# Start phase of the first block: input loads moved to one DMA queue, idle-time matmuls added on TensorE, small preparatory operations reordered

A Trainium2 kernel in Tile, reviewed for correctness before it was run.

## The reference

~~~python
import math
import jax
import jax.numpy as jnp
from jax import lax
import numpy as np
D_MODEL = 1024
BATCH = 1
SEQ = 256
DEPTH = 2
GRID_W = 64
CTX_LEN = 256
EPS = 1e-6
NEG_INF = -1e30
N_MOD = 6
D_FF = 4 * D_MODEL
ROPE_BASE = 10000.0
HY_WIDTH = D_MODEL // 2
HY_SHORT = 3
HY_EMB = 33
HY_BANDS = (HY_EMB - 1) // 2
HY_HIDDEN = 64
HY_TARGET = 1e-2
HY_FAST_PCT = 0.3
HY_SLOW_PCT = 1.5
HY_MIN_DECAY = -math.log(HY_TARGET) / HY_SLOW_PCT
HY_MAX_DECAY = -math.log(HY_TARGET) / HY_FAST_PCT
ATT_HEADS = 8
ATT_KV_HEADS = 2
ATT_GROUP = ATT_HEADS // ATT_KV_HEADS
HEAD_DIM = 64
ATT_WIDTH = ATT_HEADS * HEAD_DIM
KV_WIDTH = ATT_KV_HEADS * HEAD_DIM
WINDOW = 128
BLOCK = 128
EV_IN = 3 * HY_WIDTH + ATT_WIDTH + 2 * KV_WIDTH
EV_OUT = HY_WIDTH + ATT_WIDTH
RET_HEADS = 4
RET_DK = D_MODEL // RET_HEADS
RET_DV = 2 * RET_DK
RET_CHUNK = 128
RET_QK = RET_HEADS * RET_DK
RET_V = RET_HEADS * RET_DV
OD_IN = 2 * RET_QK + 3 * RET_V
OD_OUT = RET_V
N_EVEN = (DEPTH + 1) // 2
N_ODD = DEPTH // 2
kernel_name = 'hybrid_hyena_swa_retention_dit'
def rms_norm(x, g):
    xf = x.astype(jnp.float32)
    y = xf * lax.rsqrt(jnp.mean(xf * xf, axis=-1, keepdims=True) + EPS)
    return (y * g.astype(jnp.float32)).astype(x.dtype)
def modulate(h, shift, scale):
    return h * (1 + scale) + shift
def sq_relu_mlp(h, w1, w2):
    return jnp.square(jax.nn.relu(h @ w1)) @ w2
def rotate_half(x, cos, sin):
    x1, x2 = jnp.split(x, 2, axis=-1)
    return jnp.concatenate([x1 * cos - x2 * sin, x2 * cos + x1 * sin], axis=-1)
def rope_2d(x, pos_row, pos_col):
    half, quarter = HEAD_DIM // 2, HEAD_DIM // 4
    inv = ROPE_BASE ** (-jnp.arange(quarter, dtype=jnp.float32) / quarter)
    parts = []
    for xa, pos in ((x[..., :half], pos_row), (x[..., half:], pos_col)):
        ang = pos[:, None] * inv[None, :]
        parts.append(rotate_half(xa, jnp.cos(ang)[:, None, :].astype(x.dtype), jnp.sin(ang)[:, None, :].astype(x.dtype)))
    return jnp.concatenate(parts, axis=-1)
def rope_1d(x, pos):
    inv = ROPE_BASE ** (-jnp.linspace(0.0, 1.0, RET_DK // 2, dtype=jnp.float32))
    ang = pos[:, None] * inv[None, :]
    return rotate_half(x, jnp.cos(ang), jnp.sin(ang))
def short_conv(u, w, b):
    L = u.shape[1]
    up = jnp.pad(u, ((0, 0), (1, 1), (0, 0)))
    return up[:, :L] * w[0] + up[:, 1:L + 1] * w[1] + up[:, 2:] * w[2] + b
def hyena_filter_freq(L, w1, b1, w2, b2, w3, freq, decay):
    f32 = jnp.float32
    t = (jnp.arange(L, dtype=f32) / L)[:, None]
    bands = jnp.linspace(1e-4, HY_BANDS - 1, HY_BANDS, dtype=f32)
    ang = 2.0 * math.pi * t * bands[None, :]
    z = jnp.concatenate([t, jnp.cos(ang), -jnp.sin(ang)], axis=-1)
    fr = freq.astype(f32)
    hid = jnp.sin(fr * (z @ w1.astype(f32) + b1.astype(f32)))
    hid = jnp.sin(fr * (hid @ w2.astype(f32) + b2.astype(f32)))
    h = (hid @ w3.astype(f32)).reshape(L, 2, HY_WIDTH)
    h = h * jnp.exp(-t[:, :, None] * jnp.abs(decay.astype(f32))[None])
    h_pos, h_neg = h[:, 0], h[1:, 1]
    norm = jnp.sqrt(jnp.sum(h_pos * h_pos, axis=0) + jnp.sum(h_neg * h_neg, axis=0))
    h_circ = jnp.concatenate([h_pos, jnp.zeros((1, HY_WIDTH), f32), h_neg[::-1]], axis=0) / norm
    return jnp.fft.rfft(h_circ, axis=0)
def hyena(u, conv_w, conv_b, bias, filt):
    L = u.shape[1]
    x0, x1, v = jnp.split(short_conv(u, conv_w, conv_b), 3, axis=-1)
    z = v * x1
    hf = hyena_filter_freq(L, *filt)
    zf = jnp.fft.rfft(z.astype(jnp.float32), n=2 * L, axis=1)
    y = jnp.fft.irfft(zf * hf[None], n=2 * L, axis=1)[:, :L].astype(z.dtype)
    return x0 * (y + z * bias)
def softmax_with_sink(s, sink):
    col = jnp.broadcast_to(sink, s.shape[:-1] + (1,))
    return jax.nn.softmax(jnp.concatenate([s, col], axis=-1), axis=-1)[..., :-1]
def latent_window_attention(q, k, v, k_c, v_c, sink):
    B, S = q.shape[:2]
    nb = S // BLOCK
    n_win = 3 * BLOCK
    scale = HEAD_DIM ** -0.5
    qb = q.reshape(B, nb, BLOCK, ATT_KV_HEADS, ATT_GROUP, HEAD_DIM)
    def band(t):
        tp = jnp.pad(t, ((0, 0), (BLOCK, BLOCK), (0, 0), (0, 0))).reshape(B, nb + 2, BLOCK, ATT_KV_HEADS, HEAD_DIM)
        return jnp.concatenate([tp[:, :-2], tp[:, 1:-1], tp[:, 2:]], axis=2)
    kw, vw = band(k), band(v)
    q_off = jnp.arange(BLOCK)[:, None]
    k_off = jnp.arange(n_win)[None, :] - BLOCK
    key_pos = jnp.arange(nb)[:, None, None] * BLOCK + k_off[None]
    valid = (jnp.abs(q_off - k_off) <= WINDOW)[None] & (key_pos >= 0) & (key_pos < S)
    s_loc = jnp.einsum('bnqkgd,bnskd->bkgnqs', qb, kw).astype(jnp.float32) * scale
    s_loc = jnp.where(valid, s_loc, NEG_INF)
    s_ctx = jnp.einsum('bnqkgd,bckd->bkgnqc', qb, k_c).astype(jnp.float32) * scale
    sink_b = sink.astype(jnp.float32).reshape(1, ATT_KV_HEADS, ATT_GROUP, 1, 1, 1)
    p = softmax_with_sink(jnp.concatenate([s_loc, s_ctx], axis=-1), sink_b).astype(v.dtype)
    o = (jnp.einsum('bkgnqs,bnskd->bnqkgd', p[..., :n_win], vw)
         + jnp.einsum('bkgnqc,bckd->bnqkgd', p[..., n_win:], v_c))
    return o.reshape(B, S, ATT_WIDTH)
def context_attention(q_c, k_c, v_c, sink):
    B, Lc = q_c.shape[:2]
    qg = q_c.reshape(B, Lc, ATT_KV_HEADS, ATT_GROUP, HEAD_DIM)
    s = jnp.einsum('bqkgd,bskd->bkgqs', qg, k_c).astype(jnp.float32) * HEAD_DIM ** -0.5
    p = softmax_with_sink(s, sink.astype(jnp.float32).reshape(1, ATT_KV_HEADS, ATT_GROUP, 1, 1)).astype(v_c.dtype)
    return jnp.einsum('bkgqs,bskd->bqkgd', p, v_c).reshape(B, Lc, ATT_WIDTH)
def even_mixer(h_c, h_l, w_in, w_out, conv_w, conv_b, hy_w1, hy_b1, hy_w2, hy_b2, hy_w3, hy_freq,
               hy_decay, hy_bias, sink, pos_row, pos_col, need_ctx_out):
    filt = (hy_w1, hy_b1, hy_w2, hy_b2, hy_w3, hy_freq, hy_decay)
    i_q = 3 * HY_WIDTH
    i_k = i_q + ATT_WIDTH
    i_v = i_k + KV_WIDTH
    def heads(p):
        B, L, _ = p.shape
        return (p[..., i_q:i_k].reshape(B, L, ATT_HEADS, HEAD_DIM),
                p[..., i_k:i_v].reshape(B, L, ATT_KV_HEADS, HEAD_DIM),
                p[..., i_v:].reshape(B, L, ATT_KV_HEADS, HEAD_DIM))
    p_l = h_l @ w_in
    p_c = h_c @ w_in
    q_l, k_l, v_l = heads(p_l)
    q_c, k_c, v_c = heads(p_c)
    q_l = rope_2d(q_l, pos_row, pos_col)
    k_l = rope_2d(k_l, pos_row, pos_col)
    y_l = jnp.concatenate([hyena(p_l[..., :i_q], conv_w, conv_b, hy_bias, filt),
                           latent_window_attention(q_l, k_l, v_l, k_c, v_c, sink)], axis=-1) @ w_out
    y_c = None
    if need_ctx_out:
        y_c = jnp.concatenate([hyena(p_c[..., :i_q], conv_w, conv_b, hy_bias, filt),
                               context_attention(q_c, k_c, v_c, sink)], axis=-1) @ w_out
    return y_c, y_l
def chunk_retention(q, k, v, state, log_gamma):
    B, H, L, _ = q.shape
    n = L // RET_CHUNK
    idx = jnp.arange(RET_CHUNK, dtype=jnp.float32)
    diff = idx[:, None] - idx[None, :]
    dmask = jnp.exp(jnp.where(diff >= 0, diff[None] * log_gamma[:, None, None], -jnp.inf))
    xi = jnp.exp((idx + 1)[None, :] * log_gamma[:, None])[..., None]
    zeta = jnp.exp((RET_CHUNK - 1 - idx)[None, :] * log_gamma[:, None])[..., None]
    g_chunk = jnp.exp(RET_CHUNK * log_gamma)[:, None, None]
    def to_chunks(t):
        return t.reshape(B, H, n, RET_CHUNK, t.shape[-1]).transpose(2, 0, 1, 3, 4)
    def step(R, inp):
        qn, kn, vn = inp
        inner = jnp.einsum('bhid,bhjd->bhij', qn, kn) * dmask
        o = jnp.einsum('bhij,bhje->bhie', inner, vn) + jnp.einsum('bhid,bhde->bhie', qn * xi, R)
        R = g_chunk * R + jnp.einsum('bhjd,bhje->bhde', kn * zeta, vn)
        return R, o
    state, o = lax.scan(step, state, (to_chunks(q), to_chunks(k), to_chunks(v)))
    return o.transpose(1, 2, 0, 3, 4).reshape(B, H, L, RET_DV), state
def retention_direction(q_c, k_c, v_c, q_l, k_l, v_l, log_gamma):
    B, H, Lc = q_c.shape[:3]
    Ll = q_l.shape[2]
    pos_c = jnp.arange(Lc, dtype=jnp.float32)
    pos_l = Lc + jnp.arange(Ll, dtype=jnp.float32)
    state0 = jnp.zeros((B, H, RET_DK, RET_DV), jnp.float32)
    o_c, state_c = chunk_retention(rope_1d(q_c, pos_c), rope_1d(k_c, pos_c), v_c, state0, log_gamma)
    o_l, _ = chunk_retention(rope_1d(q_l, pos_l), rope_1d(k_l, pos_l), v_l, state_c, log_gamma)
    return o_c, o_l
def head_rms(o):
    o = o * lax.rsqrt(jnp.mean(o * o, axis=-1, keepdims=True) + EPS)
    B, H, L, dv = o.shape
    return o.transpose(0, 2, 1, 3).reshape(B, L, H * dv)
def retention_mixer(h_c, h_l, w_in, w_out, log_rate, need_ctx_out):
    def split(p):
        B, L, _ = p.shape
        f32 = jnp.float32
        q = p[..., :RET_QK].reshape(B, L, RET_HEADS, RET_DK).transpose(0, 2, 1, 3).astype(f32)
        k = p[..., RET_QK:2 * RET_QK].reshape(B, L, RET_HEADS, RET_DK).transpose(0, 2, 1, 3).astype(f32) * RET_DK ** -0.5
        v = p[..., 2 * RET_QK:2 * RET_QK + RET_V].reshape(B, L, RET_HEADS, RET_DV).transpose(0, 2, 1, 3).astype(f32)
        g_f = p[..., 2 * RET_QK + RET_V:2 * RET_QK + 2 * RET_V]
        g_b = p[..., 2 * RET_QK + 2 * RET_V:]
        return q, k, v, g_f, g_b
    q_l, k_l, v_l, gf_l, gb_l = split(h_l @ w_in)
    q_c, k_c, v_c, gf_c, gb_c = split(h_c @ w_in)
    log_gamma = -jnp.exp(log_rate.astype(jnp.float32))
    def flip(t):
        return t[:, :, ::-1]
    of_c, of_l = retention_direction(q_c, k_c, v_c, q_l, k_l, v_l, log_gamma[0])
    ob_c, ob_l = retention_direction(flip(q_c), flip(k_c), flip(v_c), flip(q_l), flip(k_l), flip(v_l), log_gamma[1])
    def merge(o_f, o_b, g_f, g_b):
        y = jax.nn.silu(g_f) * head_rms(o_f).astype(g_f.dtype) + jax.nn.silu(g_b) * head_rms(o_b).astype(g_b.dtype)
        return y @ w_out
    y_l = merge(of_l, flip(ob_l), gf_l, gb_l)
    y_c = None
    if need_ctx_out:
        y_c = merge(of_c, flip(ob_c), gf_c, gb_c)
    return y_c, y_l
def setup_inputs(seed: int = 0) -> dict:
    key = jax.random.key(seed)
    ks = jax.random.split(key, 32)
    D = D_MODEL
    def nrm(k, shape, scale):
        return jax.random.normal(k, shape, jnp.float32) * scale
    hy_base = jnp.linspace(HY_MIN_DECAY, HY_MAX_DECAY, HY_WIDTH, dtype=jnp.float32)
    ret_base = -(5.0 + jnp.arange(RET_HEADS, dtype=jnp.float32)) * math.log(2.0)
    return {
        'x': nrm(ks[0], (BATCH, SEQ, D), 1.0),
        'c': nrm(ks[1], (BATCH, D), 1.0),
        'ctx': nrm(ks[2], (BATCH, CTX_LEN, D), 1.0),
        'c_ctx': nrm(ks[3], (D,), 1.0),
        'ada_w': nrm(ks[4], (DEPTH, D, N_MOD * D), 0.5 * D ** -0.5),
        'ada_b': nrm(ks[5], (DEPTH, N_MOD * D), 0.01),
        'norm_mix_g': 1.0 + nrm(ks[6], (DEPTH, D), 0.02),
        'norm_mlp_g': 1.0 + nrm(ks[7], (DEPTH, D), 0.02),
        'mlp_w1': nrm(ks[8], (DEPTH, D, D_FF), D ** -0.5),
        'mlp_w2': nrm(ks[9], (DEPTH, D_FF, D), D_FF ** -0.5),
        'ev_w_in': nrm(ks[10], (N_EVEN, D, EV_IN), D ** -0.5),
        'ev_w_out': nrm(ks[11], (N_EVEN, EV_OUT, D), EV_OUT ** -0.5),
        'hy_conv_w': nrm(ks[12], (N_EVEN, HY_SHORT, 3 * HY_WIDTH), HY_SHORT ** -0.5),
        'hy_conv_b': nrm(ks[13], (N_EVEN, 3 * HY_WIDTH), 0.02),
        'hy_w1': nrm(ks[14], (N_EVEN, HY_EMB, HY_HIDDEN), HY_EMB ** -0.5),
        'hy_b1': nrm(ks[15], (N_EVEN, HY_HIDDEN), 0.1),
        'hy_w2': nrm(ks[16], (N_EVEN, HY_HIDDEN, HY_HIDDEN), HY_HIDDEN ** -0.5),
        'hy_b2': nrm(ks[17], (N_EVEN, HY_HIDDEN), 0.1),
        'hy_w3': nrm(ks[18], (N_EVEN, HY_HIDDEN, 2 * HY_WIDTH), HY_HIDDEN ** -0.5),
        'hy_freq': 1.0 + nrm(ks[19], (N_EVEN, HY_HIDDEN), 0.1),
        'hy_decay': hy_base * (1.0 + nrm(ks[20], (N_EVEN, 2, HY_WIDTH), 0.05)),
        'hy_bias': nrm(ks[21], (N_EVEN, HY_WIDTH), 1.0),
        'attn_sink': nrm(ks[22], (N_EVEN, ATT_HEADS), 0.5),
        'od_w_in': nrm(ks[23], (N_ODD, D, OD_IN), D ** -0.5),
        'od_w_out': nrm(ks[24], (N_ODD, OD_OUT, D), OD_OUT ** -0.5),
        'ret_log_rate': ret_base + nrm(ks[25], (N_ODD, 2, RET_HEADS), 0.05),
        'final_g': 1.0 + nrm(ks[26], (D,), 0.02),
    }
def reference(x, c, ctx, c_ctx, ada_w, ada_b, norm_mix_g, norm_mlp_g, mlp_w1, mlp_w2,
              ev_w_in, ev_w_out, hy_conv_w, hy_conv_b, hy_w1, hy_b1, hy_w2, hy_b2, hy_w3, hy_freq,
              hy_decay, hy_bias, attn_sink, od_w_in, od_w_out, ret_log_rate, final_g):
    n_tok = x.shape[1]
    rows = n_tok // GRID_W
    grid_r, grid_c = jnp.meshgrid(jnp.arange(rows, dtype=jnp.float32),
                                  jnp.arange(GRID_W, dtype=jnp.float32), indexing='ij')
    pos_row = grid_r.reshape(-1)
    pos_col = grid_c.reshape(-1)
    c_act = jax.nn.silu(c)
    cc_act = jax.nn.silu(c_ctx)
    for i in range(DEPTH):
        need_ctx_out = i < DEPTH - 1
        mod_l = (c_act @ ada_w[i] + ada_b[i])[:, None, :]
        mod_c = cc_act @ ada_w[i] + ada_b[i]
        sh_a, sc_a, g_a, sh_m, sc_m, g_m = jnp.split(mod_l, N_MOD, axis=-1)
        csh_a, csc_a, cg_a, csh_m, csc_m, cg_m = jnp.split(mod_c, N_MOD, axis=-1)
        h_l = modulate(rms_norm(x, norm_mix_g[i]), sh_a, sc_a)
        h_c = modulate(rms_norm(ctx, norm_mix_g[i]), csh_a, csc_a)
        j = i // 2
        if i % 2 == 0:
            y_c, y_l = even_mixer(h_c, h_l, ev_w_in[j], ev_w_out[j], hy_conv_w[j], hy_conv_b[j],
                                  hy_w1[j], hy_b1[j], hy_w2[j], hy_b2[j], hy_w3[j], hy_freq[j],
                                  hy_decay[j], hy_bias[j], attn_sink[j], pos_row, pos_col, need_ctx_out)
        else:
            y_c, y_l = retention_mixer(h_c, h_l, od_w_in[j], od_w_out[j], ret_log_rate[j], need_ctx_out)
        x = x + g_a * y_l
        x = x + g_m * sq_relu_mlp(modulate(rms_norm(x, norm_mlp_g[i]), sh_m, sc_m), mlp_w1[i], mlp_w2[i])
        if need_ctx_out:
            ctx = ctx + cg_a * y_c
            ctx = ctx + cg_m * sq_relu_mlp(modulate(rms_norm(ctx, norm_mlp_g[i]), csh_m, csc_m), mlp_w1[i], mlp_w2[i])
    return rms_norm(x, final_g)
_drawn_inputs = setup_inputs
def setup_inputs(seed=0):
    import zlib
    import numpy as np
    out = dict(_drawn_inputs(seed))
    spreads = {}
    factors = {'norm_mix_g': 3.505,
     'norm_mlp_g': 15.06,
     'hy_conv_b': 4.22,
     'attn_sink': 8.0,
     'final_g': 21.186,
     'od_w_in': 4.47,
     'od_w_out': 4.481,
     'ret_log_rate': 8.0}
    for name, (base, spread) in spreads.items():
        noise = np.random.default_rng([zlib.crc32(name.encode()), seed]).standard_normal(out[name].shape)
        drawn = base * np.exp(spread * noise) if base else spread * noise
        out[name] = jnp.asarray(drawn.astype(out[name].dtype))
    for name, factor in factors.items():
        out[name] = (out[name] * factor).astype(out[name].dtype)
    return out
~~~

## The kernel before

This version passed the check below.

Parts that the change does not touch are left out, as marked.

~~~python
import math
from contextlib import nullcontext
import numpy as np
import concourse.bass as bass
import concourse.tile as tile
from concourse import mybir
F32 = mybir.dt.float32
F32R = mybir.dt.float32r
BF16 = mybir.dt.bfloat16
AF = mybir.ActivationFunctionType
ALU = mybir.AluOpType
AX = mybir.AxisListType
P = 128
D = 1024
KT = 8
SEQ = 256
TOK = 512
D_FF = 4096
EPS = 1e-6
GRID_W = 64
HY = 512
NFREQ = 256
NEG = -1e30
TWO_PI = 2.0 * math.pi
MAGIC = 1.5 * 2.0**23
RET_HEADS = 4
MLP1_TAGS = ((("qh", "ql"), ("kh0", "kl0")), (("kh1", "kl1"), ("vh", "vl")))
PRIO = 400
NORM_PRIO = 700
START_PRIO = 2000
T2_MLP, T2_EVEN, T2_ODD = 8, 8, 6
EVEN_MORE = 1
ORDER = (0, 4, 1, 5, 2, 3)
SLOT0 = (2, 2, 2)
SLOTS = ((1, 1, 1, 1, 0, 2), (1, 1, 1, 1, 1, 1), (1, 1, 1, 1, 1, 1), (1, 1, 1, 2, 1, 1))
SPREAD2 = 2
SH_A, SC_A, G_A, SH_M, SC_M, G_M = range(6)
PAR = {}
# ... lines 39 to 46 left out
N_PAR = _n
CST = {}
# ... lines 49 to 52 left out
N_CST = _n
def unit_list():
    u = []
    def a(name, kts, c0):
        u.append((name, tuple(kts), tuple(range(c0, c0 + 128))))
    def b(name, cols, js=range(4)):
# ... lines 59 to 102 left out
class Build:
# ... lines 104 to 111 left out
    def dump(self, name, ap):
        if self.dbg is not None and name in self.dbg:
            self.nc.sync.dma_start(self.dbg[name], ap)
    def mm(self, o, lhsT, rhs, start, stop):
        return self.PE.matmul(o, lhsT=lhsT, rhs=rhs, start=start, stop=stop)
    def mm3(self, o, lhs, rhs, first, last):
# ... lines 118 to 125 left out
    def psm(self):
        return self.ps.tile([P, 512], F32, tag="m", name="psm", bufs=3)
    def psa(self):
        return self.ps.tile([P, 512], F32, tag="a", name="psa", bufs=3)
    def four(self):
        return [self.psm(), self.psm(), self.psm(), self.psa()]
    def psd(self):
        return self.ps.tile([P, 512], F32, tag="d", name="psd", bufs=1)
    def psn(self):
        return self.ps.tile([P, 512], F32, tag="n", name="psn", bufs=1)
    def t2(self, n=512):
        return self.tmp2.tile([P, n], F32, tag="t2", name="t2", bufs=self.n_t2)
    def nq(self):
        return self.tmp.tile([P, 512], F32, tag="nq", name="nq", bufs=4)
    def raw(self, src):
        t = self.wp.tile([P, 1024], F32, tag="raw", name="raw", bufs=5)
# ... lines 142 to 147 left out
    def make_unit(self, src=None):
        with self.tc.high_priority(PRIO):
            src = src or self.unit_raw()
            hi = self.wp.tile([P, 1024], F32R, tag="wh", name="wh", bufs=3)
            lo = self.wp.tile([P, 1024], F32R, tag="wl", name="wl", bufs=3)
# ... lines 153 to 167 left out
    def ada_out(self, layer, ps, n, runs):
        sb = self.tmp.tile([P, n], F32, tag="ad", name="ad", bufs=1)
# ... lines 170 to 196 left out
    def first_copy(self, ps):
        sb = self.tmp.tile([P, P], F32, tag="ad", name="ad", bufs=1)
        self.S.copy(sb, ps[:, 0:P])
        return sb
    def first_turn(self, ps, sb):
        self.mm(ps[:, 0:4], sb, self.cst[:, CST["sel"][0] : CST["sel"][1]], True, True)
    def first_mod(self, ps, kt):
# ... lines 204 to 222 left out
    def ada_rows(self, layer, vec, n):
        for kt in range(KT):
            src = self.raw(self.I["adat"][layer, vec, kt])
            for i in range(n):
                junk = self.tmp2.tile([P, 1024], F32, tag="ac", name="ac", bufs=2)
# ... lines 228 to 251 left out
    def square(self, kt, g):
        sq = self.nq()
        self.S.activation(sq[:, g], self.res[:, kt, g], AF.Square)
        return sq
    def sums(self, T, n):
        acc = self.nq()
        g = slice(0, T)
# ... lines 259 to 292 left out
    def inv_sqrt(self, x, n, count, eps=EPS):
        V = self.V
        r, a = (self.small.tile([P, 4], F32, tag=f"nw{i}", name="nw")[:, :n] for i in range(2))
# ... lines 296 to 323 left out
    def norm_late(self, layer, sh, sc, h, part):
# ... lines 325 to 339 left out
        with self.tc.manual_schedule(engines={mybir.EngineType.PE}):
# ... lines 341 to 348 left out
            self.rms = self.tmp2.tile([P, SEQ + 2], F32, tag="diff", name="rms", bufs=1)
            with self.tc.high_priority(NORM_PRIO):
                self.S.copy(self.rms, ps[:, : SEQ + 2])
    def norm_proj(self, layer, sh, sc, h, part):
        lat, ctx = slice(0, SEQ), slice(SEQ, TOK)
        acc, both, late = self.begun
        prio = lambda: self.tc.high_priority(NORM_PRIO)
        def mod(g, *kts, flush=False):
            with prio():
                self.modulated(layer, sh, sc, both if g is lat else other, h, kts, g, self.nq if flush else self.t2)
                if flush:
                    self.lows()
        with self.tc.manual_schedule(engines=self.engines):
# ... lines 362 to 383 left out
            mod(lat, 6, 7)
            part(2, ctx, (0, 1))
            with prio():
                self.lows()
            self.make_ahead()
            mod(ctx, 6, 7, flush=True)
            part(3, lat, (0, 1))
            self.make_ahead()
            part(3, ctx, (0, 1))
    def split(self, pool, tag, src, n):
        hi = pool.tile([P, n], F32R, tag=tag, name="hi")
        lo = pool.tile([P, n], F32R, tag=tag, name="lo")
# ... lines 396 to 426 left out
    def proj_a(self, h, T, ps=None, u=None, g=None, kts=range(8), first=0, last=7):
        ps = self.psm() if ps is None else ps
        wh, wl = u or self.unit()
        g = g or slice(0, T)
# ... lines 431 to 434 left out
    def tail(self, h, T, layer, vec, ms):
        lat, ctx = slice(0, SEQ), slice(SEQ, TOK)
        acc = self.sums(TOK, 6)
        us = [self.unit(1) for _ in ms]
        pss = [self.psm() for _ in ms]
        both = self.psn()[:, lat]
        prio = lambda: self.tc.high_priority(NORM_PRIO)
        with self.tc.manual_schedule(engines=self.engines):
# ... lines 443 to 447 left out
            with prio():
                self.add_res(pss[1], layer, vec, ms[1], lat)
            self.proj_a(h, T, pss[0], us[0], ctx, kts=range(4))
            with prio():
                rs = self.rstd_first(acc, 6, lat)
                dg = self.diagonal(rs, 2, self.nq())
            self.proj_a(h, T, pss[0], us[0], ctx, kts=range(4, 8))
            self.add_res(pss[0], layer, vec, ms[0], ctx)
            self.proj_a(h, T, pss[1], us[1], ctx, kts=range(5))
            with prio():
                self.mm(both, self.ones, dg, True, True)
            self.make_ahead()
            self.proj_a(h, T, pss[1], us[1], ctx, kts=range(5, 8))
        self.begun = acc, both, lambda: self.add_res(pss[1], layer, vec, ms[1], ctx)
    def mlp(self, layer, T, spread=0, pool=None):
        tc = self.tc
        with nullcontext(pool) if pool else tc.tile_pool(name="mlp", bufs=1, reuse_waits="tile") as pool:
            if layer == 0:
                self.tmp2, self.n_t2 = pool, T2_MLP
                self.cond = pool.tile([P, 2, 1024], F32, tag="cond", name="cond")
                self.nc.sync.dma_start(self.cond, self.I["ccrow"])
            TW = T if layer == 0 else T + 2
            h = self.h_tiles(pool, TW)
# ... lines 471 to 479 left out
            if layer == 0:
                with tc.issue_after(self.last_act):
                    self.S.activation(self.cond, self.cond, AF.Silu)
            def evac(g, m, ps):
                if m == 0:
                    tags = [("hh", "hl")] * 2 if layer == 0 else MLP1_TAGS[g % 2]
                    hid[g] = [[pool.tile([P, 4 * T], F32R, tag=x, name="hid", bufs=1 if layer else 4) for x in pair] for pair in tags]
# ... lines 487 to 502 left out
            def w1(g):
# ... lines 504 to 508 left out
                for m in range(m0, 8):
                    evac(g, m, self.proj_a(h, TW, self.psa() if layer and g == 0 and m < 6 else None))()
                    with self.tc.issue_after(end), self.tc.issue_after(self.last_lo):
                        self.more(spread)
# ... lines 513 to 532 left out
    def h_tiles(self, pool, T):
        h = []
        self.h_whole = []
        for i in range(2):
            hh = pool.tile([P, 4 * T], F32R, tag=f"hx{i}", name="hx")
            hl = pool.tile([P, 4 * T], F32R, tag=f"hy{i}", name="hy")
# ... lines 539 to 541 left out
    def sine(self, o, ps, par):
        V = self.V
        fr, b = par
        a = self.nq()[:, :P]
        k = self.nq()[:, :P]
# ... lines 547 to 552 left out
        c1 = 6.28125
        c2 = float(np.float32(np.round((TWO_PI - c1) * 2**21) / 2**21))
        c3 = float(np.float32(TWO_PI - c1 - c2))
        for c in (c1, c2, c3):
            V.scalar_tensor_tensor(a, k, -c, a, op0=ALU.mult, op1=ALU.add)
            yield
        lim = 3.1415925
        V.tensor_scalar(a, a, lim, -lim, op0=ALU.min, op1=ALU.max)
        self.S.activation(o, a, AF.Sin)
    def start_loads(self, pool):
        nc, I = self.nc, self.I
        self.hp = pool.tile([P, 256], F32, tag="c2", name="hyp")
        nc.scalar.dma_start(self.hp, I["hyp"])
        nc.scalar.dma_start(self.cst, I["cst"])
        self.first_in = {}
        self.first_w = []
        def ada0(kt, tiles):
            parts = []
            for i, t in enumerate(tiles):
                n = t.shape[-1]
                c, o = divmod(i * n, 1024)
                self.last_load = nc.sync.dma_start(t, I["ada0"][kt, c, :, o : o + n]).ins
                parts += [t[:, 512 * j : 512 * j + 512] for j in range(n // 512)]
            self.first_in[kt] = parts[:2], parts[2:]
        def raw(n):
            return [self.wp.tile([P, 1024], F32, tag="raw", name="raw", bufs=5) for _ in range(n)]
        def unit(halves=False):
            t = raw(1)[0]
            for x in range(2 if halves else 1):
                g = slice(512 * x, 512 * x + 512) if halves else slice(0, 1024)
                nc.sync.dma_start(t[:, g], I["w"][self.unit_made, :, g])
                if x == 0 and halves:
                    yield
# ... lines 586 to 588 left out
        whole = lambda *tags: [pool.tile([P, 1024], F32, tag=x, name="ada0") for x in tags]
        ada0(0, raw(2))
        u = unit(True)
        next(u)
        ada0(1, raw(2))
        next(u)
        ada0(2, whole("hr", "hi"))
        self.hid = pool.tile([P, 256], F32, tag="c2", name="hid")
        yield
        next(unit())
        x0 = pool.tile([P, 2, 1024], F32, tag="x0", name="ada0")
        ada0(3, [x0[:, 0], x0[:, 1]])
        self.row = pool.tile([P, 1536], F32, tag="pt", name="row")
        ada0(4, whole("pt", "pt"))
        next(unit())
        self.w3 = pool.tile([P, 1024], F32, tag="pt", name="w3")
        nc.sync.dma_start(self.row, I["hyrow"])
        nc.sync.dma_start(self.w3, I["w3"])
        for kt in (5, 6):
            ada0(kt, [pool.tile([P, 512], F32, tag="c2", name="ada0") for _ in range(4)])
# ... lines 609 to 612 left out
    def start(self, pool, h, loads):
        tc, nc, V, S, G = self.tc, self.nc, self.V, self.S, self.G
        next(loads)
        hp = self.hp
        lat, ctx = slice(0, SEQ), slice(SEQ, TOK)
        everything = slice(0, TOK)
        engines = {mybir.EngineType.PE, mybir.EngineType.Activation, mybir.EngineType.DVE, mybir.EngineType.SP}
        b1, b2, fr = (self.par[:, PAR["hy"][0] + i : PAR["hy"][0] + i + 1] for i in range(3))
        t0 = CST["tneg"][0]
        dexp = pool.tile([P, 2, 2, 512], F32, tag="zt", name="dexp")
        ht = self.ht = pool.tile([P, 2, 2, 512], F32, tag="zt", name="ht")
# ... lines 624 to 629 left out
        with tc.manual_schedule(engines=engines):
            sq = {}
            def square(kt):
                sq[kt] = self.t2()
                S.activation(sq[kt], self.res[:, kt], AF.Square)
            def add(a, b):
                self.tt(sq[a], sq[a], sq.pop(b), ALU.add)
            def table(f):
                S.activation(self.small.tile([P, 4], F32, tag="pre", name="pre")[:, 0:1], self.eps, f)
            def weights_hi(kt):
                j, x = kt // 2, kt % 2
                if x == 0:
                    ws[j] = [self.wp.tile([P, 1024], F32R, tag=t, name=n, bufs=3) for t, n in (("wh", "hi"), ("wl", "lo"))]
                c = slice(512 * x, 512 * x + 512)
                S.copy(ws[j][0][:, c], self.first_w[j][:, c])
            def weights_lo(kt):
                j, x = kt // 2, kt % 2
                c = slice(512 * x, 512 * x + 512)
                self.lo(ws[j][1][:, c], self.first_w[j][:, c], ws[j][0][:, c])
            def layer(lhs, rhs):
                ps = self.psa()
                for t in range(2):
                    self.PE.matmul(ps[half[t], :P], lhsT=lhs[half[t]], rhs=rhs[half[t]], start=True, stop=True, tile_position=(64 * t, 64 * t))
                return ps
            table(AF.Silu)
            g0 = self.par[:, PAR["mix_g0"][0] : PAR["mix_g0"][1]]
            V.tensor_scalar(g0, g0, -0.5 / D, None, op0=ALU.mult)
            sums = self.psn()
            square(0)
            square(1)
            add(0, 1)
            square(2)
            square(3)
            c0 = PAR["cc"][0]
            S.activation(self.csil[:, :, 0:2], self.par[:, c0 : c0 + 16].rearrange("p (k i) -> p k i", i=2), AF.Silu)
            self.mm(sums, self.ones, sq[0], True, False)
            add(2, 3)
            square(4)
            square(5)
            pm = layer(hp[:, 0:64], hp[:, 64:192])
            self.mm(sums, self.ones, sq[2], False, False)
            add(4, 5)
            square(6)
            square(7)
            self.mm(sums, self.ones, sq[4], False, False)
            add(6, 7)
            self.mm(sums, self.ones, sq[6], False, True)
            table(AF.Abs_reciprocal_sqrt)
            sine = self.sine(hid[:, 0:P], pm[:, :P], (fr, b1))
            steps(sine, 6)
            ps = self.first_mm(0)
            next(loads)
            w3, row = self.w3, self.row
            psr, r0, q = self.t2(), self.t2(), self.t2()
            for g in (lat, ctx):
                S.activation(r0[:, g], sums[:, g], AF.Abs_reciprocal_sqrt, bias=self.eps, scale=1.0 / D)
                S.activation(q[:, g], r0[:, g], AF.Square)
                V.scalar_tensor_tensor(q[:, g], sums[:, g], D * EPS, q[:, g], op0=ALU.add, op1=ALU.mult)
                V.scalar_tensor_tensor(psr[:, g], q[:, g], -3.0 * D, r0[:, g], op0=ALU.add, op1=ALU.mult)
                if g is lat:
                    sb = self.first_copy(ps)
                    self.first_turn(ps, sb)
            self.first_mod(ps, 0)
            weights_hi(0)
            def begin(kt, g=None):
                self.modulated(0, SH_A, SC_A, psr, h, (kt,), everything, self.nq)
            begin(0)
            weights_lo(0)
            self.lows()
            ps = self.first_mm(1)
            sb = self.first_copy(ps)
            weights_hi(1)
            pss = self.four()
            table(AF.Sin)
            steps(sine)
            def product(kt, a, b):
                w, x = ws[kt // 2], h[kt]
                for m in range(4):
                    c = (kt % 2) * 512 + m * P
                    self.mm(pss[m], w[a][:, c : c + P], x[b], kt == 0 and a == 0 and b == 0, kt == 7 and b == 1)
            def hts(i):
                psh = [self.psa(), self.psa()]
                for t in range(2):
                    self.PE.matmul(psh[t], lhsT=hid[half[t], P : 2 * P], rhs=w3[half[t], 512 * i : 512 * i + 512], start=True, stop=True, tile_position=(64 * t, 0))
                for t in range(2):
                    self.tt(ht[:, t, i], psh[t], dexp[:, t, i], ALU.mult)
            acc = None
            for kt in range(8):
                if kt == 0:
                    product(kt, 0, 0)
                    self.first_turn(ps, sb)
                    self.first_mod(ps, 1)
                    weights_lo(1)
# ... lines 723 to 729 left out
                if kt < 6:
                    ps = self.first_mm(kt + 2)
                    sb = self.first_copy(ps)
                    weights_hi(kt + 2)
                    weights_lo(kt + 2)
                if kt == 0:
                    pm = layer(hp[:, 192:256], hid[:, 0:P])
                if kt == 1:
                    steps(self.sine(hid[:, P : 2 * P], pm[:, :P], (fr, b2)))
                product(kt, 0, 1)
                if kt < 6:
                    self.first_turn(ps, sb)
                    self.first_mod(ps, kt + 2)
                if kt == 3:
                    table(AF.Exp)
                    S.activation(row[:, 0:1024], row[:, 0:1024], AF.Abs)
                if kt in (4, 5):
                    t = kt - 4
                    for i in range(2):
                        S.activation(dexp[:, t, i], row[:, 512 * i : 512 * i + 512], AF.Exp, scale=self.cst[:, t0 + t : t0 + t + 1])
                if kt in (5, 6):
                    i = kt - 5
# ... lines 752 to 754 left out
                    for t in range(2):
                        x = self.t2()
                        S.activation(x, ht[:, t, i], AF.Square)
                        if acc is None:
                            acc = x
                        else:
# ... lines 761 to 763 left out
    def filter_norm(self, pool):
# ... lines 765 to 773 left out
        eo = pool.tile([P, 2, 2, 512], F32, tag="zt", name="eo")
# ... lines 775 to 777 left out
    def filter(self, pool):
# ... lines 779 to 782 left out
        self.hr = pool.tile([P, 2, 512], F32, tag="hr", name="hr")
        self.hi = pool.tile([P, 2, 512], F32, tag="hi", name="hi")
        self.hn = pool.tile([P, 512], F32, tag="hn", name="hn")
        def spec(o, tab, which, ft, real):
            ps = self.psm()
            for t in range(2):
                self.mm(ps, dft[:, tab, t, ft * 128 : ft * 128 + 128], eo[:, which, t], t == 0, t == 1)
            a = self.t2()
            self.tt(a, ps, rn, ALU.mult)
            if real:
                self.tt(a, a, bias, ALU.add)
            S.activation(o, a, AF.Copy, scale=self.cst[:, w0 + ft : w0 + ft + 1])
        for ft in range(2):
            spec(self.hr[:, ft], 0, 0, ft, True)
            spec(self.hi[:, ft], 1, 1, ft, False)
            if ft == 0:
                yield 1
        V.memset(self.hi[0:1, 0, :], 0.0)
        spec(self.hn, 1, 0, 0, True)
        t = self.t2()
        S.copy(t[0:1, :], self.hn[0:1, :])
# ... lines 804 to 806 left out
    def conv(self, ps, idx, u=None):
        w0, b0 = PAR["conv_w"][0], PAR["conv_b"][0]
        w = [self.par[:, w0 + 12 * j + idx : w0 + 12 * j + idx + 1] for j in range(3)]
        u = self.t2() if u is None else u
        self.S.activation(u, ps, AF.Identity, scale=w[1], bias=self.par[:, b0 + idx : b0 + idx + 1])
        pv = ps.rearrange("p (g t) -> p g t", g=2)
        uv = u.rearrange("p (g t) -> p g t", g=2)
# ... lines 814 to 830 left out
    def even(self):
        tc, nc, V, S, G, I = self.tc, self.nc, self.V, self.S, self.G, self.I
        with tc.tile_pool(name="even", bufs=1, reuse_waits="tile") as pool0:
            class Sized:
                bufs = {"c2": 10, "zt": 2, "x0": 1, "y": 4, "pt": 4}
                def tile(self, shape, dt, tag, name):
                    return pool0.tile(shape, dt, tag=tag, name=name, bufs=self.bufs.get(tag, 1))
            pool = Sized()
            self.tmp2, self.n_t2 = pool0, T2_EVEN
            self.rope = pool.tile([P, 2, SEQ], F32, tag="rope", name="rope")
            self.mask = pool.tile([P, 2, P], BF16, tag="mask", name="mask")
            self.identb = pool.tile([P, P], BF16, tag="identb", name="identb")
            hy = [pool.tile([P, 2048], F32R, tag="y", name="hy") for _ in range(4)]
            cols = lambda kt: slice((kt % 4) * 512, (kt % 4) * 512 + 512)
            h = [(hy[2 * (kt // 4)][:, cols(kt)], hy[2 * (kt // 4) + 1][:, cols(kt)]) for kt in range(8)]
            everything = slice(0, TOK)
            loads = self.start_loads(pool)
            pss = self.start(pool, h, loads)
            self.first_prio.close()
            with tc.issue_after(self.last_load):
                self.dft_raw = pool.tile([P, 2, 2, 256], F32, tag="x0", name="dftraw")
                nc.sync.dma_start(self.dft_raw, I["dft"])
                nc.sync.dma_start(self.rope, I["rope2"])
                mask_f = self.t2(256)
                nc.sync.dma_start(mask_f, I["mask2"])
            V.tensor_copy(self.mask, mask_f.rearrange("p (a b) -> p a b", a=2))
            V.tensor_copy(self.identb, self.ident)
            pk, pv, pq0, pq1 = pss
            q = [None] * 4
            self.qs = q
            zt, x1, x0, cat = [], {}, None, [None] * 8
            Y, tabs, pss = {}, [], []
            table = lambda n: [x[:, P * n : P * n + P] for x in tabs]
            vz = pool.tile([P, 4, P], F32, tag="v", name="v")
            later = []
            def turn(i, z):
                if not zt:
                    zt.extend(pool.tile([P, 4, 512], F32R, tag="zt", name="zt") for _ in range(2))
                pz = self.psm()
                for t in range(4):
# ... lines 871 to 875 left out
            def item(n):
# ... lines 877 to 894 left out
                else:
                    if x0 is None:
                        x0 = pool.tile([P, 4, 512], F32, tag="x0", name="x0")
# ... lines 898 to 903 left out
            with tc.manual_schedule(engines={mybir.EngineType.PE}):
# ... lines 905 to 928 left out
                def spectrum(g, ft):
                    if ft == 0:
                        Y[g] = [pool.tile([P, 2, 2, 512], F32R, tag="y", name="y") for _ in range(2)]
                    zz = []
                    for tab in range(2):
                        ps = self.psa()
                        n = 2 * g + (ft + tab) % 2
                        self.mm3(ps, table(2 * ft + tab), (zt[0][:, n], zt[1][:, n]), True, True)
                        zz.append(ps)
                    zr, zi = zz
# ... lines 939 to 947 left out
                def spectra():
                    raw = self.raw(I["dft2"])
                    tabs.extend(pool.tile([P, 1024], F32R, tag="pt", name="dft") for _ in range(2))
# ... lines 951 to 955 left out
                    for x in ORDER:
                        if x < 4:
                            spectrum(x // 2, x % 2)
                        else:
                            u = u or self.unit()
                            self.proj_k(cat, pss, (x,), x == 4, False, u, x - 4)
                        yield
                def fills():
                    yield from halves()
                    yield from spectra()
                fill = fills()
                def slot(n=1):
                    for _ in range(n):
                        next(fill, 0)
                for x in range(3):
                    heads[0][0][x]()
# ... lines 972 to 984 left out
            S.activation(self.small.tile([P, 4], F32, tag="pre", name="pre"), self.last_sm, AF.Abs_reciprocal_sqrt)
            y = {}
            def back(g):
                ab = [self.psa(), self.psa()]
                for x, ps in enumerate(ab):
                    for ft in range(2):
# ... lines 991 to 996 left out
            back(0)
            self.proj_k(cat, pss, (6, 7), False, False)
            back(1)
            ch = pool.tile([P, 4, 512], F32R, tag="zt", name="ch")
            cl = pool.tile([P, 4, 512], F32R, tag="zt", name="cl")
            for ct in range(4):
                ps = self.psa()
                for g in range(2):
                    for x in range(2):
# ... lines 1006 to 1018 left out
            for j in (0, 1):
                self.proj_k(cat, pss, (2 * j, 2 * j + 1), False, j == 1, us[j])
            for m in range(4):
                self.add_res(pss[m], 0, G_A, m, everything)
# ... lines 1023 to 1025 left out
    def attention(self, pool, t, k, vz, cat):
        V, S = self.V, self.S
        half = [slice(64 * u, 64 * u + 64) for u in range(2)]
        e = [[], []]
        st = [[self.small.tile([P, 4], F32, tag=f"at{i}", name="at", bufs=4) for i in range(4)] for _ in range(2)]
        turned = []
        def scores(x):
            pss = [self.psa(), self.psa()]
            for c in range(1 if x < 2 else 2):
                o = x * P + c * P
# ... lines 1036 to 1073 left out
        def turn(x):
            if not turned:
                turned.extend(pool.tile([P, 6, SEQ], F32, tag="pt", name="pt") for _ in range(2))
# ... lines 1077 to 1102 left out
    def odd(self, stop=False):
        tc, nc, V, S, G, I = self.tc, self.nc, self.V, self.S, self.G, self.I
        with tc.tile_pool(name="odd", bufs=1, reuse_waits="tile") as pool:
            self.tmp2, self.n_t2 = pool, T2_ODD
            h = self.h_tiles(pool, TOK)
            rope = pool.tile([P, 6, SEQ], F32, tag="rope", name="rope1")
            nc.sync.dma_start(rope, I["rope1"])
            diff = pool.tile([P, 2, 512], F32, tag="diff", name="diff")
            nc.sync.dma_start(diff, I["diff"])
            tri = pool.tile([P, 2, P], F32, tag="tri", name="tri")
            nc.sync.dma_start(tri, I["tri"])
            lg = pool.tile([P, 8], F32, tag="lg", name="lg")
# ... lines 1115 to 1131 left out
            def heads_qk(hd):
# ... lines 1133 to 1140 left out
                qh = pool.tile([P, 2, 2, SEQ], F32R, tag="qh", name="qh")
                ql = pool.tile([P, 2, 2, SEQ], F32R, tag="ql", name="ql")
                k = [
                    (pool.tile([P, 2, TOK], F32R, tag=f"kh{d}", name="kh"), pool.tile([P, 2, TOK], F32R, tag=f"kl{d}", name="kl"))
# ... lines 1145 to 1163 left out
            def values():
# ... lines 1165 to 1173 left out
                vh = pool.tile([P, 4, 512], F32R, tag="vh", name="vh")
                vl = pool.tile([P, 4, 512], F32R, tag="vl", name="vl")
# ... lines 1176 to 1179 left out
            def scores(hd, q, k):
                out = []
                for d in range(2):
                    E = self.t2()
                    S.activation(E, diff[:, d], AF.Exp, scale=lg[:, 4 * d + hd : 4 * d + hd + 1])
                    ms = slice(0, P) if d == 0 else slice(384, 512)
                    self.tt(E[:, ms], E[:, ms], tri[:, d], ALU.mult)
                    pa, pb = self.psa(), self.psa()
                    if d == 0:
                        blocks = [(pa, 0, 0, (0, 256), 0), (pa, 256, 1, (128, 256), 0), (pb, 0, 2, (0, 256), 256), (pb, 256, 3, (0, 256), 128)]
                    else:
                        blocks = [(pa, 0, 0, (0, 128), 384), (pa, 128, 1, (0, 256), 256), (pb, 0, 2, (0, 256), 128), (pb, 256, 3, (0, 256), 0)]
                    sh = pool.tile([P, 896], F32R, tag=f"sh{d}", name="sh")
                    sl = pool.tile([P, 896], F32R, tag=f"sl{d}", name="sl")
# ... lines 1194 to 1208 left out
            def gates():
                sg = pool.tile([P, 2, 2, 512], F32, tag="sg", name="sg")
                for d in range(2):
# ... lines 1212 to 1220 left out
                    for t in range(2):
                        S.activation(sg[:, d, t], pss[t], AF.Silu)
                return sg
            place = (
# ... lines 1225 to 1227 left out
            def outs(s, v, sg):
                for t in range(2):
                    ss = self.small.tile([P, 4], F32, tag="ss", name="ss")[:, :2]
                    pso = []
                    for d in range(2):
                        ps = self.psn() if t and d else self.psa()
                        pso.append(ps)
                        bl = place[d][t]
# ... lines 1236 to 1243 left out
            def yt(sg):
                yh = pool.tile([P, 4, SEQ], F32R, tag="yh", name="yth", bufs=2)
                yl = pool.tile([P, 4, SEQ], F32R, tag="yl", name="ytl", bufs=2)
                for t in range(2):
                    ps = self.psa()
                    for b in range(4):
                        self.PE.transpose(ps[:, b * P : b * P + P], sg[:, 0, t, b * P : b * P + P], self.ident)
# ... lines 1251 to 1255 left out
            def od_out(y, mps=range(4)):
                for mp in mps:
                    wh, wl = self.unit()
                    ps = self.psa()
                    for x in range(2):
                        for b in range(4):
# ... lines 1262 to 1305 left out
    def run(self, stop=None):
        tc, nc, V, S, G, I = self.tc, self.nc, self.V, self.S, self.G, self.I
        from contextlib import ExitStack
        with ExitStack() as es:
            self.keep = es.enter_context(tc.tile_pool(name="keep", bufs=1))
            self.small = es.enter_context(tc.tile_pool(name="small", bufs=2))
            self.tmp = es.enter_context(tc.tile_pool(name="tmp", bufs=1))
            self.wp = es.enter_context(tc.tile_pool(name="wp", bufs=3))
            self.ps = es.enter_context(tc.tile_pool(name="ps", bufs=4, space=bass.MemoryType.PSUM))
            keep = self.keep
            self.first_prio = ExitStack()
            self.first_prio.enter_context(tc.high_priority(START_PRIO))
            self.par = keep.tile([P, N_PAR], F32, tag="par", name="par")
            self.cst = keep.tile([P, N_CST], F32, tag="cst", name="cst")
            self.res = keep.tile([P, KT, TOK], F32, tag="res", name="res")
            for k0, k1 in ((0, 2), (2, 4), (4, 6), (6, 7), (7, 8)):
                nc.sync.dma_start(self.res[:, k0:k1], I["x"][:, k0:k1])
            nc.scalar.dma_start(self.par, I["par"])
            self.ident = self.cst[:, CST["ident"][0] : CST["ident"][1]]
            self.ones = keep.tile([P, P], F32, tag="ones", name="ones")
            V.memset(self.ones, 1.0)
            self.eps = keep.tile([P, 1], F32, tag="eps", name="eps")
            V.memset(self.eps, EPS)
            self.csil = keep.tile([P, KT, 32], F32, tag="csil", name="csil")
            V.memset(self.csil, 0.0)
            self.nsink = keep.tile([P, 8], F32, tag="nsink", name="nsink")
            s0 = PAR["sink"][0]
            V.tensor_scalar(self.nsink, self.par[:, s0 : s0 + 8], -1.0, None, op0=ALU.mult)
            self.mod = [keep.tile([P, 6, KT, 2], F32, tag=f"mod{i}", name="mod") for i in range(2)]
            G.memset(self.mod[1], 0.0)
            self.even()
            self.dump("res0", self.res)
            if stop == "even":
                return
            self.adas = [self.ada_rows(0, G_M, 2)] + [self.ada_rows(1, v, 2) for v in (SH_A, SC_A)] + [self.ada_rows(1, v, 1) for v in (G_A, SH_M, SC_M, G_M)]
            self.mlp(0, TOK, 1)
            self.dump("res1", self.res)
            if stop == "mlp0":
                return
            self.odd(stop == "odd")
            self.dump("res2", self.res)
    def final(self, hs):
        lat = slice(0, SEQ)
        f0 = PAR["fin_g"][0]
        banks = [[self.psa(), self.psa()], [self.psa(), self.psn()]]
        scaled = {}
        sums = self.psd()
        def product(m):
            ps = self.proj_a(hs, SEQ)
            with self.tc.high_priority(NORM_PRIO):
                self.add_res(ps, 1, G_M, m, lat)
        def scale(m):
            with self.tc.high_priority(NORM_PRIO):
                scaled[m] = self.t2(SEQ)
                g = self.par[:, f0 + m : f0 + m + 1]
                if m < 7:
                    self.S.activation(scaled[m], self.res[:, m, lat], AF.Copy, scale=g)
# ... lines 1363 to 1368 left out
        with self.tc.manual_schedule(engines={mybir.EngineType.PE}):
            for m in range(6):
                product(m)
                scale(m)
                if m > 1:
                    turn(m - 2)
            acc = self.sums(SEQ, 6)
            product(6)
            scale(6)
# ... lines 1378 to 1383 left out
            turn(6)
            sums = self.rstd_sums(parts, lat, sums)
            turn(7)
        with self.tc.high_priority(NORM_PRIO):
            rs = self.inv_sqrt(sums, 2, D)
            for t in range(2):
                y = self.wp.tile([P, 1024], F32, tag="raw", name="y", bufs=5)
                for i in range(2):
# ... lines 1392 to 1394 left out
                    else:
                        self.V.tensor_scalar(o, banks[t][i], r, None, op0=ALU.mult)
                    (self.nc.sync if i == 0 else self.nc.scalar).dma_start(self.out[t, :, 512 * i : 512 * i + 512], o)
def constants():
    f4 = np.float32
    c = {}
    cst = np.zeros((P, N_CST), f4)
    cst[:, CST["ident"][0] : CST["ident"][1]] = np.eye(P)
    for t in range(2):
        cst[:, CST["tneg"][0] + t] = -((np.arange(P) + P * t).astype(f4) / f4(SEQ))
        w = np.full(P, 2.0 / 512)
        if t == 0:
            w[0] = 1.0 / 512
        cst[:, CST["wf"][0] + t] = w
    for j in range(4):
        for i in range(2):
            cst[32 * j + i, CST["sel"][0] + 2 * (j % 2) + i] = 1.0
    c["cst"] = cst
    t = np.arange(256)
    ks = np.concatenate([t[::2], t[1::2]])
# ... lines 1415 to 1443 left out
    c["mask2"] = np.concatenate([np.where(j <= i, 0.0, NEG), np.where(j >= i, 0.0, NEG)], 1).astype(f4)
    cc = np.arange(512)[None, :]
    c["diff"] = np.stack([np.maximum(cc - i, 0), np.maximum(i + 384 - cc, 0)], 1).astype(f4)
    c["tri"] = np.stack([j >= i, j <= i], 1).astype(f4)
    return c
def arrange(a):
    f = {}
    def feat(v):
        return np.asarray(v).reshape(-1, P).T
    x = np.concatenate([a["x"][0], a["ctx"][0]], 0)
    f["x"] = np.ascontiguousarray(x.T.reshape(KT, P, TOK).transpose(1, 0, 2))
    aw = a["ada_w"].reshape(2, KT, P, 6, 1024)
    f["ada"] = np.ascontiguousarray(aw[0:1].transpose(0, 3, 1, 2, 4))
    f["adat"] = np.ascontiguousarray(aw.reshape(2, 1024, 6, KT, P).transpose(0, 2, 3, 4, 1))
    f["ccrow"] = np.tile(np.stack([a["c"][0], a["c_ctx"]])[None], (P, 1, 1))
    first = aw[0][:, :, [SH_A, SC_A]].reshape(2, 2, 2, P, 2, KT, P)
    f["ada0"] = np.ascontiguousarray(first.transpose(5, 1, 3, 2, 0, 4, 6)).reshape(KT, 2, P, 1024)
    par = np.zeros((P, N_PAR), np.float32)
    def put(name, v):
        par[:, PAR[name][0] : PAR[name][1]] = v
    put("cc", np.stack([feat(a["c"][0]), feat(a["c_ctx"])], 2).reshape(P, 16))
    for i in range(2):
        put(f"mix_g{i}", feat(a["norm_mix_g"][i]))
# ... lines 1467 to 1471 left out
    put("sink", np.tile(a["attn_sink"], (P, 1)))
    put("rate", np.tile(a["ret_log_rate"][0].reshape(1, 8), (P, 1)))
    par[:, PAR["hy"][0] : PAR["hy"][1]] = np.tile(np.stack([a["hy_b1"][0], a["hy_b2"][0], a["hy_freq"][0]], 1), (2, 1))
    f["par"] = par
    c = constants()
    hyp = np.zeros((2, 64, 256), np.float32)
    hyp[:, :33, 0:64] = a["hy_w1"][0]
    hyp[:, :33, 64:192] = c.pop("_z").reshape(33, 2, P).transpose(1, 0, 2)
    hyp[:, :, 192:256] = a["hy_w2"][0]
    f["hyp"] = hyp.reshape(P, 256)
    f["w3"] = np.tile(a["hy_w3"][0], (2, 1))
    f["hyrow"] = np.tile(np.concatenate([a["hy_decay"][0].reshape(-1), a["hy_bias"][0].reshape(-1)])[None], (P, 1))
# ... lines 1484 to 1504 left out
def kernel(**inputs):
    import concourse.bacc as bacc
    from concourse.bass_utils import run_bass_kernel_spmd
    arrays = arrange({k: np.asarray(v) for k, v in inputs.items()})
    nc = bacc.Bacc("TRN2", target_bir_lowering=False, num_devices=1)
    I = {
        n: nc.dram_tensor(f"in_{n}", v.shape, mybir.dt.from_np(v.dtype), kind="ExternalInput").ap()
        for n, v in arrays.items()
    }
    out = nc.dram_tensor("out", (2, P, D), F32, kind="ExternalOutput").ap()
# ... lines 1515 to 1519 left out
~~~

## The change

The change aims to shorten the start of the kernel. The parameter, constant and Hyena-input loads move from the ScalarE queue to the SP queue, so that ScalarE can begin the squares at once. Small matmuls of `self.ones` by itself go into a spare PSUM tile, so that TensorE stays busy and its clock is warm when the real products begin. Work that needs the parameters early without cause (`g0`, the Silu of `csil`, `nsink`) moves to just before its first use, and the copy and turn of the first ada result move to the second half of the norm loop.

~~~diff
--- before.py
+++ after.py
@@ -561,10 +561,10 @@
         self.S.activation(o, a, AF.Sin)
     def start_loads(self, pool):
         nc, I = self.nc, self.I
         self.hp = pool.tile([P, 256], F32, tag="c2", name="hyp")
-        nc.scalar.dma_start(self.hp, I["hyp"])
-        nc.scalar.dma_start(self.cst, I["cst"])
+        nc.sync.dma_start(self.hp, I["hyp"])
+        nc.sync.dma_start(self.cst, I["cst"])
         self.first_in = {}
         self.first_w = []
         def ada0(kt, tiles):
             parts = []
@@ -650,54 +650,64 @@
                 ps = self.psa()
                 for t in range(2):
                     self.PE.matmul(ps[half[t], :P], lhsT=lhs[half[t]], rhs=rhs[half[t]], start=True, stop=True, tile_position=(64 * t, 64 * t))
                 return ps
+            idle = self.psa()
+            def fill(n):
+                for _ in range(n):
+                    self.mm(idle[:, 0:P], self.ones, self.ones, True, True)
             table(AF.Silu)
-            g0 = self.par[:, PAR["mix_g0"][0] : PAR["mix_g0"][1]]
-            V.tensor_scalar(g0, g0, -0.5 / D, None, op0=ALU.mult)
+            fill(12)
             sums = self.psn()
             square(0)
             square(1)
             add(0, 1)
             square(2)
             square(3)
-            c0 = PAR["cc"][0]
-            S.activation(self.csil[:, :, 0:2], self.par[:, c0 : c0 + 16].rearrange("p (k i) -> p k i", i=2), AF.Silu)
             self.mm(sums, self.ones, sq[0], True, False)
+            fill(3)
             add(2, 3)
             square(4)
             square(5)
+            self.mm(sums, self.ones, sq[2], False, False)
             pm = layer(hp[:, 0:64], hp[:, 64:192])
-            self.mm(sums, self.ones, sq[2], False, False)
+            fill(1)
             add(4, 5)
             square(6)
             square(7)
             self.mm(sums, self.ones, sq[4], False, False)
             add(6, 7)
             self.mm(sums, self.ones, sq[6], False, True)
+            c0 = PAR["cc"][0]
+            S.activation(self.csil[:, :, 0:2], self.par[:, c0 : c0 + 16].rearrange("p (k i) -> p k i", i=2), AF.Silu)
             table(AF.Abs_reciprocal_sqrt)
+            g0 = self.par[:, PAR["mix_g0"][0] : PAR["mix_g0"][1]]
+            V.tensor_scalar(g0, g0, -0.5 / D, None, op0=ALU.mult)
             sine = self.sine(hid[:, 0:P], pm[:, :P], (fr, b1))
             steps(sine, 6)
             ps = self.first_mm(0)
             next(loads)
             w3, row = self.w3, self.row
             psr, r0, q = self.t2(), self.t2(), self.t2()
             for g in (lat, ctx):
                 S.activation(r0[:, g], sums[:, g], AF.Abs_reciprocal_sqrt, bias=self.eps, scale=1.0 / D)
+                if g is ctx:
+                    sb = self.first_copy(ps)
+                    fill(2)
+                    self.first_turn(ps, sb)
                 S.activation(q[:, g], r0[:, g], AF.Square)
                 V.scalar_tensor_tensor(q[:, g], sums[:, g], D * EPS, q[:, g], op0=ALU.add, op1=ALU.mult)
                 V.scalar_tensor_tensor(psr[:, g], q[:, g], -3.0 * D, r0[:, g], op0=ALU.add, op1=ALU.mult)
-                if g is lat:
-                    sb = self.first_copy(ps)
-                    self.first_turn(ps, sb)
             self.first_mod(ps, 0)
             weights_hi(0)
+            fill(4)
             def begin(kt, g=None):
                 self.modulated(0, SH_A, SC_A, psr, h, (kt,), everything, self.nq)
             begin(0)
             weights_lo(0)
             self.lows()
             ps = self.first_mm(1)
+            fill(5)
             sb = self.first_copy(ps)
             weights_hi(1)
             pss = self.four()
             table(AF.Sin)
@@ -854,8 +864,10 @@
                 mask_f = self.t2(256)
                 nc.sync.dma_start(mask_f, I["mask2"])
             V.tensor_copy(self.mask, mask_f.rearrange("p (a b) -> p a b", a=2))
             V.tensor_copy(self.identb, self.ident)
+            s0 = PAR["sink"][0]
+            V.tensor_scalar(self.nsink, self.par[:, s0 : s0 + 8], -1.0, None, op0=ALU.mult)
             pk, pv, pq0, pq1 = pss
             q = [None] * 4
             self.qs = q
             zt, x1, x0, cat = [], {}, None, [None] * 8
@@ -1319,19 +1331,17 @@
             self.cst = keep.tile([P, N_CST], F32, tag="cst", name="cst")
             self.res = keep.tile([P, KT, TOK], F32, tag="res", name="res")
             for k0, k1 in ((0, 2), (2, 4), (4, 6), (6, 7), (7, 8)):
                 nc.sync.dma_start(self.res[:, k0:k1], I["x"][:, k0:k1])
-            nc.scalar.dma_start(self.par, I["par"])
+            nc.sync.dma_start(self.par, I["par"])
             self.ident = self.cst[:, CST["ident"][0] : CST["ident"][1]]
             self.ones = keep.tile([P, P], F32, tag="ones", name="ones")
             V.memset(self.ones, 1.0)
             self.eps = keep.tile([P, 1], F32, tag="eps", name="eps")
             V.memset(self.eps, EPS)
             self.csil = keep.tile([P, KT, 32], F32, tag="csil", name="csil")
             V.memset(self.csil, 0.0)
             self.nsink = keep.tile([P, 8], F32, tag="nsink", name="nsink")
-            s0 = PAR["sink"][0]
-            V.tensor_scalar(self.nsink, self.par[:, s0 : s0 + 8], -1.0, None, op0=ALU.mult)
             self.mod = [keep.tile([P, 6, KT, 2], F32, tag=f"mod{i}", name="mod") for i in range(2)]
             G.memset(self.mod[1], 0.0)
             self.even()
             self.dump("res0", self.res)
~~~

## The check

The check is the build for the chip, then a run in the instruction-level simulator with its race detector on. The run must end, and the outputs must be finite and agree with the reference within bounds. The ways it can end:

A. it passes
B. a data race: two accesses to the same memory (SBUF, PSUM or DRAM) that nothing orders, a PSUM bank conflict among them
C. a semaphore race: a wait that different increments can meet, or an increment or clear that is not ordered with a wait and can change what the wait sees
D. deadlock or hang: instructions wait on each other for ever, whether the build finds the cycle, the simulator stops, or the run times out
E. NaN or inf turns up in an output or on the way
F. wrong values: finite, but they differ from the reference by more than the check allows
G. a read of memory that was never written or still holds another tile's data, or an access out of bounds
H. the build refuses the kernel: no space, an operand or instruction that the hardware rules do not allow, or a check of the builder such as low-precision accumulation
I. the chip stops the program with an error

## The review, before the run

**PSUM slots of tag "a" (most risk).** `idle = self.psa()` is a new user of a tag with three slots.
- First writes come in this order: `idle` at `fill(12)`, `pm` in `layer(hp[:, 0:64], ...)`, `pss[3]` (the `psa` of `four()`) in `product(0, 0, 0)`, then the second `pm` in trip kt == 0.
- The last write to `idle` is `fill(5)`, which precedes `product` in PE order. At the second `pm`, therefore, at most the first `pm` and `pss[3]` can still be held, and the slot of `idle` is free.
- `hts` takes two slots at kt 5 and 6. By then both `pm` tiles have been consumed by `sine`, so `pss[3]` plus two makes three.
- The body of `first_mm` is not shown. Its serial use (mm, copy, turn, mod, then the next mm) fits one bank. If it drew from tag "a" instead, `idle`, `pm` and its tile would fill three slots at `first_mm(0)`. Before `first_mm(1)` its own tile is finished at `first_mod(ps, 0)`, so the tag still suffices.
- No slot cycle is found.

**Bank use.** The tags m, a, d and n have 3 + 3 + 1 + 1 = 8 banks, so `idle` has a bank to itself while it lives. Only PE touches it, and every fill is a complete group (`True, True`). Its start flag clears written-bits in its own bank only, so the open accumulation in `sums` (tag n) is untouched by `fill(3)` and `fill(1)`. The next tile in that slot is also first written by PE, and matmuls complete in program order. `pss[3]` and `pm` both open with start set, so no stale sum can enter. Nothing reads `idle`.

**Reads of unwritten memory.** `fill` reads `self.ones`, written by `V.memset(self.ones, 1.0)` before `even()`, and Tile orders the two. `hp`, `cst` and `par` keep their tiles and only change issuing engine, so each reader still waits on the load's completion.

**SP queue.** The moved loads go to fresh tiles and wait for no slot. The first part of `start_loads` uses 2 + 1 + 2 = 5 raw slots out of 5. Later raw loads still follow `first_mm(0)`, as before. Tag "c2" has 10 buffers: `hp`, `hid` and 2 × 4 for kt 5 and 6. No load waits on something queued behind it.

**csil.** The Silu now comes after `square(7)` but before `first_mm(0)`, the first visible consumer. The memset of the whole tile precedes it. `c0` is set directly above its use.

**g0.** The in-place scaling of `mix_g0` moves below the sums, still ahead of `first_mod(ps, 0)` and `begin(0)`. It runs once.

**nsink.** It is written in `even()` after `start` and before attention. The tile is in `keep`, `par` is still live, and `s0` is defined again locally. `run` shows no other use of `s0`.

**Norm loop.** ScalarE order is now r0 lat, q lat, r0 ctx, copy, q ctx.
- `first_copy` waits for `first_mm(0)`, which waits only for earlier work.
- `fill(2)` needs neither side, and `first_turn` waits for the copy.
- `sb` (tag "ad", one buffer) is freed by that turn before the next copy.
- `g is ctx` compares the very object in the tuple, so the branch runs once.
- VectorE and ScalarE reads of `sums` share one bank, but Tile orders them and their relative order is unchanged.

**layer moved behind the sq[2] product.** `pm` is still made before `self.sine(...)`, and PE needs only the `hp` load for it.

**Build rules.** The fill is an fp32 matmul, 128 × 128 by 128 columns, output within one bank. It is the same kind of matmul as those into `sums`.

**Numerics.** No operand or formula that reaches an output changes.

The place that deserves the least trust is the life of `idle` among the three "a" slots, because it is the only new resource and `first_mm` is hidden. The counts still close.

Chances: A 93%, B 2%, C 0.5%, D 2%, E 0.3%, F 0.7%, G 0.5%, H 0.8%, I 0.2%.

Forecast: A

## The result

The version passed the check. It also gave the right result on a Trainium2 chip.

## Which parts matter

Each of these was run through the same check:

- the change without its part at lines 565 to 566 (from `nc.scalar.dma_start(self.hp, I["hyp"])`) of the kernel before: passed the check
- the change without its part at lines 1323 to 1333 (from `nc.scalar.dma_start(self.par, I["par"])`) of the kernel before: passed the check

## Why

The version passes the check and gives the right result on a Trainium2 chip. Two further runs, each with one part of the change left out, also pass. Both of them keep the fills and, apart from the early `nsink`, the reordering, so these rest on the whole version's pass and on the code.

**The spare PSUM tile.** `idle = self.psa()` joins a tag with three slots. It receives 12 + 3 + 1 + 2 + 4 + 5 = 27 matmuls, and the last of them, `fill(5)`, stands before `product(kt, 0, 0)` in the PE order. The first `pm` is the second tile of the tag, and `pss[3]` from `four()` can take the third slot. When the second `pm` comes in trip kt == 0, `idle` has no accesses left and its slot is free. At `hts`, `pss[3]` and two `psh` tiles make exactly three. The bodies of `first_mm` and `first_mod` are not printed, so the exact total rests on the pass.

A small slip would be `idle = self.psn()`. Tag "n" has one slot. `fill(12)` would take it, and the first matmul into `sums` would come next in PE order and need it. The release would follow only `fill(5)`, which stands behind that matmul in the same order. The matmul would wait for a fill queued behind it: a deadlock (not run).

**The open sum.** `fill(3)` and `fill(1)` stand between the four matmuls into `sums`, and each fill matmul is a whole group (`True, True`). The Trainium skill's page "PSUM — Partial Sum Buffer" says a starting matmul clears the written-bits of its whole bank in the quadrants it writes. `idle` has another bank, so `sums` keeps its bits. `sums` takes all 512 columns of its bank. On a chip, had the fills gone into spare columns of a bank that holds an open sum, the next matmul into that sum would have overwritten its partial value (not run).

**The load queue.** `hp`, `cst` and `par` now go through `nc.sync`. The skill's page "DMA: Bandwidth & Descriptors" says that one queue does not make completions come in order. What keeps each reader safe is therefore Tile's wait on that reader's own load, whichever engine issues it. The three destinations are new tiles and wait for no slot. The two partial runs, one with `hp` and `cst` back on ScalarE and one with `par` back, show that the check also passes with either part on the other queue.

**The in-place scale.** `V.tensor_scalar(g0, g0, -0.5 / D, ...)` still runs once and still precedes `first_mod(ps, 0)` and `begin(0)`. The loop builds `psr` as r0 · ((sum + D·EPS)·r0² − 3D), which needs the factor −0.5/D. A consumer of `g0` placed before that line would use a gain off by a factor of −2D = −2048 (not run).

**`nsink`.** It reads one part of `par` and writes another tile, so repeating it is harmless. The run without the part at lines 1323 to 1333 keeps the old computation beside the new one, and it passes. `g0` has no such tolerance.

**The norm loop.** ScalarE runs r0 lat, q lat, r0 ctx, copy, q ctx. The copy waits for `first_mm(0)`, which needs nothing behind the copy. `first_turn` waits for the copy. `csil` is written before `first_mm(0)`.

The evidence does not settle how much time the change saves. No run removes only the fills or only the reordering.

## On a chip

A simulator pass alone would leave open timing-dependent faults and whether the fills really warm the TensorE clock. The reported chip run closes the question of right values for that run, but no timing is shown. The clock effect rests on the skill's page "TensorE: Matmul & The Clock Gate", which ties the clock to recent activity.

## The review in hindsight

The forecast was right. The deciding step was the count for tag "a": "The last write to `idle` is `fill(5)`, which precedes `product` in PE order." That bounds the life of the only new resource, and the later uses then add up to three at most.

The review also tied the start flag of the fills to their own bank, which closes the likeliest route to wrong values. It named the unprinted `first_mm` as the weak spot and worked through the case in which that function drew from the same tag.

One line was less complete than it could be. "The tile is in `keep`, `par` is still live" shows that the new place of `nsink` is safe, but not that computing it twice would be safe too. The run with the old computation left in shows that.

## What to carry to other kernels

When filler work is added to an engine's fixed order, find the filler's last write and count the slots of its tag at every later tile, not only at the place of insertion. A filler matmul that starts a group needs a bank with no open accumulation in the quadrants it writes, because the start clears the written-bits of the whole bank there. When preparatory operations move, check the in-place ones against their first reader, and make sure they still run exactly once. For a load moved to another queue, check that each reader waits for that load's own completion, which queue order does not give, and that the load waits for nothing queued behind it.
